# A change to a kernel

A Trainium2 kernel in Tile. Each change is traced through the code before it is run; then its result is given, and at the end why.

## The inputs

From the reference program:

~~~python
D_MODEL = 1024
BATCH = 1
SEQ = 512
DEPTH = 2
CHUNK = 64
QBLK = 128
POOL_WINDOWS = (2, 4, 8, 16)
POOL_GROUP = D_MODEL // 8
POOL_WIDTH = POOL_GROUP * len(POOL_WINDOWS)
DSA_HEADS = 8
DSA_HEAD_DIM = D_MODEL // 16
DSA_WIDTH = DSA_HEADS * DSA_HEAD_DIM
KV_RANK = D_MODEL // 8
IDX_HEADS = 4
IDX_DIM = D_MODEL // 16
TOPK_MAX = 256
MIX_WIDTH = POOL_WIDTH + DSA_WIDTH
EVEN_SPLITS = (POOL_WIDTH,
               POOL_WIDTH + DSA_WIDTH,
               POOL_WIDTH + DSA_WIDTH + KV_RANK,
               POOL_WIDTH + DSA_WIDTH + KV_RANK + IDX_HEADS * IDX_DIM,
               POOL_WIDTH + DSA_WIDTH + KV_RANK + IDX_HEADS * IDX_DIM + IDX_DIM)
EVEN_IN = EVEN_SPLITS[-1] + IDX_HEADS
GDN_HEADS = 8
GDN_HEAD_DIM = D_MODEL // GDN_HEADS
GDN_WIDTH = GDN_HEADS * GDN_HEAD_DIM
SHORT_CONV = 4
ODD_SPLITS = (3 * GDN_WIDTH, 4 * GDN_WIDTH, 4 * GDN_WIDTH + GDN_HEADS)
ODD_IN = 4 * GDN_WIDTH + 2 * GDN_HEADS
D_FF = (8 * D_MODEL // 3) // 128 * 128
FFN_CONV = 3
~~~

The reference program's inputs, by name, type and shape:

~~~text
x: float32 [1, 512, 1024]
c: float32 [1, 1024]
e_mod_w: float32 [1, 1024, 3072]
e_mod_b: float32 [1, 3072]
e_w_in: float32 [1, 1024, 1476]
e_pool_w: float32 [1, 4, 128, 128]
e_pool_scale: float32 [1, 512]
e_kv_norm: float32 [1, 128]
e_w_uk: float32 [1, 8, 128, 64]
e_w_uv: float32 [1, 8, 128, 64]
e_w_out: float32 [1, 1024, 1024]
e_ln_g: float32 [1, 1024]
e_ln_b: float32 [1, 1024]
o_mod_w: float32 [1, 1024, 3072]
o_mod_b: float32 [1, 3072]
o_w_in: float32 [1, 1024, 4112]
o_conv_w: float32 [1, 4, 3072]
o_a_log: float32 [1, 8]
o_dt_bias: float32 [1, 8]
o_out_norm: float32 [1, 128]
o_w_out: float32 [1, 1024, 1024]
o_ln_g: float32 [1, 1024]
o_ln_b: float32 [1, 1024]
f_mod_w: float32 [2, 1024, 3072]
f_mod_b: float32 [2, 3072]
f_w_up: float32 [2, 1024, 5376]
f_conv_w: float32 [2, 3, 5376]
f_conv_b: float32 [2, 5376]
f_w_down: float32 [2, 2688, 1024]
f_ln_g: float32 [2, 1024]
f_ln_b: float32 [2, 1024]
~~~

## The kernel

This version passes the check below. Parts that the changes do not touch are left out, as marked.

~~~python
import math
from contextlib import ExitStack
import concourse.bass as bass
import concourse.tile as tile
from concourse import bass_utils, mybir
from concourse.masks import make_identity, make_lower_triangular, make_upper_triangular
from concourse._compat import with_exitstack
F32 = mybir.dt.float32
F32R = mybir.dt.float32r
AF = mybir.ActivationFunctionType
ALU = mybir.AluOpType
P = 128
S = 512
D = 1024
NB = S // P
KC = D // P
DFF = 2688
NF = DFF // P
ALPHA = 4.0 ** 0.25
LN_EPS = 1e-5
RMS_EPS = 1e-6
class Trunk:
    def __init__(self, ctx, tc, a, out, subs):
        self.tc, self.nc, self.a, self.out, self.subs = tc, tc.nc, a, out, subs
        pool = lambda name, **k: ctx.enter_context(tc.tile_pool(name=name, **k))
# ... lines 26 to 28 left out
        self.psum = pool("psum", bufs=5, space=bass.MemoryType.PSUM)
        self.dram = pool("scratch", bufs=1, space=bass.MemoryType.DRAM)
        self.uid = 0
        self.gens = []
    def nm(self, s):
        self.uid += 1
        return f"{s}_{self.uid}"
    def go(self, gen, rate=1):
        self.gens.append((gen, rate))
    def pump(self, n=1):
        for _ in range(n):
            for item in list(self.gens):
                for _ in range(item[1]):
                    if next(item[0], self) is self:
                        self.gens.remove(item)
                        break
    def drain(self):
        while self.gens:
            self.pump()
    BUFS = {"wr": 3, "wh": 5, "wl": 5, "h4": 8, "g4": 14, "t": 4, "c": 5, "sub": 1, "x": 4, "xn": 2, "gate": 1, "mr": 2, "acc": 1}
    def b(self, tag, shape, dt=F32):
        return self.big.tile(shape, dt, tag=tag, name=self.nm(tag), bufs=self.BUFS[tag])
    def s(self, shape, tag, dt=F32, bufs=2):
        return self.sm.tile(shape, dt, tag=tag, name=self.nm(tag), bufs=bufs)
    def ps(self, tag="chain"):
        return self.psum.tile([P, 512], F32, tag=tag, name=self.nm(tag), bufs={"main": 4, "chain": 3, "side": 1}[tag])
    def split(self, src, shape, htag, ltag, lo_eng=None):
        nc = self.nc
        hi, lo = self.b(htag, shape, F32R), self.b(ltag, shape, F32R)
        nc.scalar.activation(hi, src, AF.Copy)
        (lo_eng or nc.vector).tensor_tensor(lo, src, hi.bitcast(F32), op=ALU.subtract)
        return hi, lo
    def mm3(self, ps, l, r, start, stop):
        mm = self.nc.tensor.matmul
        mm(ps, l[0], r[0], start=start, stop=False)
        mm(ps, l[0], r[1], start=False, stop=False)
        mm(ps, l[1], r[0], start=False, stop=stop)
    def load_w(self, src, c0, n=P, lo_eng=None):
        raw = self.b("wr", [P, KC, n])
        self.nc.sync.dma_start(raw, src[:, c0:c0 + n].rearrange("(k p) n -> p k n", p=P))
        return self.split(raw, [P, KC, n], "wh", "wl", lo_eng)
    def load_rows(self, src, r0, tags=("wh", "wl")):
        raw = self.b("wr", [P, D])
        self.nc.sync.dma_start(raw, src[r0:r0 + P, :])
        return self.split(raw, [P, D], *tags)
    FIRST = 4
    def tiles(self, kind):
        if kind == "f":
            return [(n * P, P) for f in range(NF) for n in (f, NF + f)]
        if kind == "o":
            return [(4 * D, 16)] + [(b + n * P, P) for b in (D, 2 * D, 0, 3 * D) for n in range(8)]
        return [(1152, P), (1280, P), (1408, 68), (1024, P)] + [(512 + j * P, P) for j in range(4)] + [(j * P, P) for j in (3, 2, 1, 0)]
    def prefetch(self, i):
        self.pre = []
        if i < len(self.subs):
            kind, l = self.subs[i]
            src = self.a[{"e": "e_w_in", "o": "o_w_in", "f": "f_w_up"}[kind]][l]
            self.pre = [self.load_w(src, *t) for t in self.tiles(kind)[:self.FIRST]]
    def proj(self, ps, w, h, cols=slice(0, S), ks=range(KC)):
        for k in ks:
            self.mm3(ps[:, cols], [t[:, k, :] for t in w], [t[k // 2][:, k % 2, cols] for t in h], k == 0, k == KC - 1)
    def projs(self, src, tiles, h, start=None, lo_eng=None):
        nc = self.nc
        first = self.FIRST
        ws, pss = [], []
        if start is None:
            ws = self.pre
            pss = [self.ps("main") for _ in ws]
            for half in (slice(0, S // 2), slice(S // 2, S)):
                for t, w, p in zip(tiles, ws, pss):
                    self.proj(p[:t[1]], w, h, half)
        else:
            done = [0] * first
            for b in range(4):
                next(start)
                for t in tiles[len(ws):min(first, len(ws) + 2)]:
                    ws.append(self.load_w(src, *t, nc.gpsimd))
                    pss.append(self.ps("main"))
                for n, (t, w, p) in enumerate(zip(tiles, ws, pss)):
                    self.proj(p[:t[1]], w, h, ks=range(done[n], 2 * b + 2))
                    done[n] = 2 * b + 2
        AHEAD = 2
        ahead = [self.load_w(src, *t, lo_eng) for t in tiles[first:first + AHEAD]]
        for t, p in zip(tiles, pss):
            yield p[:t[1]]
        for n in range(first, len(tiles)):
            m = tiles[n][1]
            p = self.ps("main")
            self.proj(p[:m], ahead.pop(0), h)
            if n + AHEAD < len(tiles):
                ahead.append(self.load_w(src, *tiles[n + AHEAD], lo_eng))
            yield p[:m]
    def load_x(self, tb):
        t = self.b("x", [P, D])
        self.nc.sync.dma_start(t, self.a["x"][0, tb * P:(tb + 1) * P, :])
        return t
    def columns(self, parts, name):
        nc = self.nc
        st = self.s([P, P], "stage")
        nc.gpsimd.memset(st, 0.0)
        r = 0
        for ap, n in parts:
            nc.scalar.dma_start(st[r:r + n, :], ap)
            r += n
        p = self.ps()
        nc.tensor.transpose(p[:, :P], st, self.ident)
        o = self.const.tile([P, r], F32, name=name)
        nc.vector.tensor_copy(o[:, :r], p[:, :r])
        return o
    def setup(self):
        nc, a, c = self.nc, self.a, self.const
        self.xs = []
        for tb in range(NB):
            self.xs.append(self.load_x(tb))
        self.ident = c.tile([P, P], F32, name="ident")
        make_identity(nc, self.ident)
        self.junk = c.tile([P, P], F32, name="junk")
        self.ones = c.tile([P, P], F32, name="ones")
        nc.vector.memset(self.ones, 1.0)
        self.mhalf = c.tile([P, 32], F32, name="mhalf")
        nc.vector.memset(self.mhalf, -0.5)
        self.cs = self.columns([(a["c"][0].rearrange("(k p) -> k p", p=P), KC)], "cs")
        nc.scalar.activation(self.cs[:, :KC], self.cs[:, :KC], AF.Silu)
        parts = []
        for i, (kind, l) in enumerate(self.subs):
            parts.append((a[kind + "_mod_b"][l, 0:2 * D].rearrange("(r p) -> r p", p=P), 16))
            parts.append((a[kind + "_ln_g"][l].rearrange("(r p) -> r p", p=P), 8))
            parts.append((a[kind + "_ln_b"][l].rearrange("(r p) -> r p", p=P), 8))
        self.pc = self.columns(parts, "pc")
    def mod_acc(self, i, j):
        nc = self.nc
        kind, l = self.subs[i]
        w = self.a[kind + "_mod_w"][l]
        acc = self.b("acc", [P, D])
        for k in range(KC):
            for q in range(2):
                part = acc[:, q * 512:(q + 1) * 512]
                raw = self.b("mr", [P, 512])
                nc.sync.dma_start(raw, w[k * P:(k + 1) * P, j * D + q * 512:j * D + (q + 1) * 512])
                if self.mod_off_dve:
                    r = part if k == 0 else raw
                    nc.scalar.activation(r, raw, AF.Copy, scale=self.cs[:, k:k + 1])
                    if k:
                        nc.gpsimd.tensor_tensor(part, part, r, op=ALU.add)
                elif k == 0:
                    nc.vector.tensor_scalar(part, raw, self.cs[:, 0:1], None, op0=ALU.mult)
                else:
                    nc.vector.scalar_tensor_tensor(part, raw, self.cs[:, k:k + 1], part, op0=ALU.mult, op1=ALU.add)
            yield
        return acc
    def mod_cols(self, i, j):
        nc = self.nc
        acc = yield from self.mod_acc(i, j)
        o = self.s([P, KC], f"modc{j}")
        for q in range(2):
            self.sum_rows(acc[:, q * 512:(q + 1) * 512], o[:, 4 * q:4 * q + 4])
            yield
        nc.vector.tensor_tensor(o, o, self.pc[:, 32 * i + 8 * j:32 * i + 8 * j + 8], op=ALU.add)
        return o
    def sum_rows(self, acc, out, tag="side"):
        n = out.shape[1]
        p = self.ps(tag)
        for k in range(n):
            self.nc.tensor.transpose(p[:, k * P:(k + 1) * P], acc[:, k * P:(k + 1) * P], self.ident)
        self.nc.vector.tensor_reduce(out, p[:, :n * P].rearrange("p (k n) -> p k n", n=P), op=ALU.add, axis=mybir.AxisListType.X)
    def mod_gb(self, i):
        nc = self.nc
        sc = yield from self.mod_cols(i, 1)
        sh = yield from self.mod_cols(i, 0)
        G = self.s([P, KC], "G")
        nc.vector.tensor_scalar(G, sc, 1.0, None, op0=ALU.add)
        B = sh
        if i > 0:
            c0 = 32 * (i - 1) + 16
            B = self.s([P, KC], "B")
            nc.vector.tensor_tensor(B, self.pc[:, c0 + 8:c0 + 16], G, op=ALU.mult)
            nc.vector.tensor_tensor(B, B, sh, op=ALU.add)
            nc.vector.tensor_tensor(G, G, self.pc[:, c0:c0 + 8], op=ALU.mult)
        self.GB = (G, B)
    def mod_gate(self, i):
        nc = self.nc
        kind, l = self.subs[i]
        row = self.b("xn", [1, D])
        nc.scalar.dma_start(row, self.a[kind + "_mod_b"][l:l + 1, 2 * D:3 * D])
        acc = yield from self.mod_acc(i, 2)
        nc.gpsimd.tensor_tensor(acc[0:1, :], acc[0:1, :], row, op=ALU.add)
        g = self.b("gate", [P, D])
        for h in range(2):
            p = self.ps("side")
            nc.tensor.matmul(p, self.ones, acc[:, h * 512:(h + 1) * 512], start=True, stop=True)
            nc.scalar.activation(g[:, h * 512:(h + 1) * 512], p, AF.Copy)
        self.gate = g
    def side(self, i):
        yield from self.affine(i)
        yield from self.mod_gate(i)
        if i + 1 < len(self.subs):
            yield from self.mod_gb(i + 1)
    def new_h(self):
        return ([self.b("h4", [P, 2, S], F32R) for _ in range(4)], [self.b("h4", [P, 2, S], F32R) for _ in range(4)])
    def make_h(self, tb, xn, h):
        nc = self.nc
        G, B = self.GB
# ... lines 231 to 242 left out
    def start(self, h):
        nc = self.nc
        kind, l = self.subs[0]
        w = self.a[kind + "_mod_w"][l]
        for b in range(4):
            col = []
            for j in (1, 0):
                accs = []
                for q in range(2):
                    raw = self.b("g4", [P, 4, 256])
                    c0 = j * D + b * 256
                    nc.sync.dma_start(raw, w[q * 512:(q + 1) * 512, c0:c0 + 256].rearrange("(k p) n -> p k n", p=P))
                    off_dve = (j, q) == (0, 1)
                    if q == 0 or off_dve:
                        acc = self.b("c", [P, 256])
                        accs.append(acc)
                    for k in range(4):
                        c = self.cs[:, 4 * q + k:4 * q + k + 1]
                        first = k == 0 and (q == 0 or off_dve)
                        if off_dve:
                            r = acc if first else self.b("c", [P, 256])
                            nc.scalar.activation(r, raw[:, k, :], AF.Copy, scale=c)
                            if not first:
                                nc.gpsimd.tensor_tensor(acc, acc, r, op=ALU.add)
                        elif first:
                            nc.vector.tensor_scalar(acc, raw[:, k, :], c, None, op0=ALU.mult)
                        else:
                            nc.vector.scalar_tensor_tensor(acc, raw[:, k, :], c, acc, op0=ALU.mult, op1=ALU.add)
                for other in accs[:-1]:
                    nc.vector.tensor_tensor(acc, acc, other, op=ALU.add)
                o = self.s([P, 2], f"sc{j}")
                self.sum_rows(acc, o, "chain")
                nc.vector.scalar_tensor_tensor(o, o, float(j), self.pc[:, 8 * j + 2 * b:8 * j + 2 * b + 2], op0=ALU.add, op1=ALU.add)
                col.append(o)
            for k in range(2):
                p = self.ps()
                for tb in range(NB):
                    nc.tensor.transpose(p[:, tb * P:(tb + 1) * P], self.xs[tb][:, (2 * b + k) * P:(2 * b + k + 1) * P], self.ident)
                t = self.b("t", [P, S])
                nc.scalar.activation(t, p, AF.Identity, scale=col[0][:, k:k + 1], bias=col[1][:, k:k + 1])
                hi, lo = h[0][b][:, k, :], h[1][b][:, k, :]
                nc.scalar.activation(hi, t, AF.Copy)
                nc.vector.tensor_tensor(lo, t, hi.bitcast(F32), op=ALU.subtract)
            yield
    def epilogue(self, i, tb, pair, h):
# ... lines 288 to 299 left out
        nc.vector.bn_aggr(mv, st)
        r = self.s([P, 1], "rstd")
        nc.vector.tensor_scalar(r, mv[:, 1:2], LN_EPS, None, op0=ALU.add)
        nc.gpsimd.tensor_tensor(r, r, self.mhalf[:, 0:1], op=ALU.pow)
        if h is not None:
            nc.vector.tensor_scalar(x, x, mv[:, 0:1], r, op0=ALU.subtract, op1=ALU.mult)
            self.make_h(tb, x, h)
        else:
            for q, c in enumerate(halves):
                nc.vector.scalar_tensor_tensor(x[:, c], x[:, c], mv[:, 0:1], self.lng[:, c], op0=ALU.subtract, op1=ALU.mult)
                nc.vector.scalar_tensor_tensor(x[:, c], x[:, c], r, self.lnb[:, c], op0=ALU.mult, op1=ALU.add)
                nc.sync.dma_start(self.out[0, tb * P:(tb + 1) * P, c], x[:, c])
    def load_ln(self, i, *tags):
        kind, l = self.subs[i]
        self.lng, self.lnb = (self.b(t, [P, D]) for t in tags)
        for t, n in ((self.lng, "_ln_g"), (self.lnb, "_ln_b")):
            self.nc.sync.dma_start(t, self.a[kind + n][l:l + 1, :].partition_broadcast(P))
    def affine(self, i):
        if i > 0:
            self.load_ln(i - 1, "gate", "acc")
            for x in self.xs:
                self.nc.gpsimd.tensor_tensor(x, x, self.lng, op=ALU.mult)
                yield
                self.nc.gpsimd.tensor_tensor(x, x, self.lnb, op=ALU.add)
                yield
    def ffn(self, i, l, h):
        nc, a = self.nc, self.a
        cw = self.columns([(a["f_conv_w"][l].rearrange("k (n p) -> (k n) p", p=P), 3 * 2 * NF)], f"cw{i}")
        cb = self.columns([(a["f_conv_b"][l].rearrange("(n p) -> n p", p=P), 2 * NF)], f"cb{i}")
        self.go(self.side(i), 2)
        gs = [self.b("g4", [P, 2, S]) for _ in range((NF + 1) // 2)]
        av = []
        tiles = self.tiles("f")
        for (c0, _), p in zip(tiles, self.projs(a["f_w_up"][l], tiles, h, self.begin)):
            n = c0 // P
            t = self.b("t", [P, S])
            nc.scalar.activation(t, p, AF.Identity, bias=cb[:, n:n + 1], scale=cw[:, 4 * NF + n:4 * NF + n + 1])
            for k in (1, 2):
                nc.vector.scalar_tensor_tensor(t[:, k:], p[:, :S - k], cw[:, 2 * NF * (2 - k) + n:2 * NF * (2 - k) + n + 1],
# ... lines 339 to 348 left out
        pss = [[self.ps(("chain", "side", "main")[max(0, 2 * tb + q - 2) if 2 * tb + q < 4 else 2]) for q in range(2)] for tb in range(NB)]
        LAST = 5
# ... lines 351 to 367 left out
        for tb in range(NB):
# ... lines 369 to 371 left out
            self.epilogue(i, tb, pss[tb], hn)
        return hn
    def run(self):
        self.setup()
        h = self.new_h()
        for i, (kind, l) in enumerate(self.subs):
            self.begin = self.start(h) if i == 0 else None
            self.mod_off_dve = kind == "e"
            h = {"e": self.even, "o": self.odd, "f": self.ffn}[kind](i, l, h)
    def out_proj(self, i, wsrc, lhs):
        kept = self.BUFS["wh"]
        pss = {}
        def mms(tb, q, f, start, stop):
            self.mm3(pss[tb][q], lhs(tb, f), [t[:, q * 512:(q + 1) * 512] for t in w[f]], start, stop)
        w = [self.load_rows(wsrc, f * P) for f in range(2)]
        for tb in (0, 1):
# ... lines 388 to 399 left out
        for tb in (0, 1):
            self.epilogue(i, tb, pss[tb], hn)
        order = [*range(KC - kept, KC), *again]
        for tb in (2, 3):
            pss[tb] = [self.ps("main") for _ in range(2)]
            for f in order:
                for q in range(2):
                    mms(tb, q, f, f == order[0], f == order[-1])
            if tb == 3:
                self.prefetch(i + 1)
            self.epilogue(i, tb, pss[tb], hn)
    def even(self, i, l, h):
        nc, a = self.nc, self.a
        mm, tr = nc.tensor.matmul, nc.tensor.transpose
        NEG = -1e30
        PAD = 16
# ... lines 416 to 490 left out
        qT = [self.b("g4", [P, 2, S]) for _ in range(2)]
# ... lines 492 to 584 left out
        for tb in (0, 1):
# ... lines 586 to 588 left out
        first = self.out_proj(i, a["e_w_out"][l], lambda tb, f: [t[f // 2][:, f % 2, tb * P:(tb + 1) * P] for t in (yh, yl)])
# ... lines 590 to 598 left out
        self.xs = [self.load_x(tb) for tb in range(NB)]
        for _ in first:
            pass
        return self.hn
    def odd(self, i, l, h):
        nc, a = self.nc, self.a
        win = a["o_w_in"][l]
        H = 8
        mm, tr = nc.tensor.matmul, nc.tensor.transpose
        def k1(name, n=P):
            return self.s([P, n], name, bufs=1)
        def bc(ap, n):
            return ap.unsqueeze(2).to_broadcast([P, ap.shape[1], n])
        def over(ap, m):
            return ap.unsqueeze(1).to_broadcast([P, m, ap.shape[1]])
        up, low, inc, off32 = k1("up"), k1("low"), k1("inc"), k1("off32")
# ... lines 615 to 625 left out
        NH = NB * H
        z, e = k1("z", 64), k1("e", 64)
        beta, t1, t2, t3, g = (k1(n, NH) for n in ("beta", "t1", "t2", "t3", "g"))
        ex = k1("ex", 3 * NH)
        eg, er, el = ex[:, :NH], ex[:, NH:2 * NH], ex[:, 2 * NH:]
        ssk, ssq = k1("ssk", NH), k1("ssq", NH)
        rk, c2, br2, rb, fq = (k1(n, NH) for n in ("rk", "c2", "br2", "rb", "fq"))
        hcol = lambda t, hd: t.rearrange("p (t h) -> p t h", h=H)[:, :, hd]
        th = lambda t: t.rearrange("p (t h) -> p t h", h=H)
        v4 = lambda p: p.rearrange("p (t s) -> p t s", s=P)
        pc = lambda t, n: t[:, n * P:(n + 1) * P]
        dram = lambda name, shape: self.dram.tile(shape, F32, name=name)
        dec_d, a_d, x_d = dram("dec_d", [H, P, S]), dram("a_d", [H, NB, P, P]), dram("x_d", [NB, NH, 32, 32])
        vb_d, og_d, kd_d, at_d = (dram(n, [NB, P, D]) for n in ("vb_d", "og_d", "kd_d", "at_d"))
        put = lambda d, hd, t: nc.sync.dma_start(d[:, :, hd * P:(hd + 1) * P].rearrange("t p d -> p t d"), t)
        def scalars(p):
            ba = self.b("c", [16, S])
            nc.scalar.activation(ba, p, AF.Copy)
            p = self.ps()
            for tb in range(NB):
                tr(p[:, 16 * tb:16 * tb + 16], ba[:, tb * P:(tb + 1) * P], self.ident[:16, :16])
            p4 = p[:, :64].rearrange("p (t x h) -> p t x h", x=2, h=H)
            z4 = z.rearrange("p (x t h) -> p t x h", x=2, h=H)
            nc.vector.tensor_copy(z4[:, :, 0, :], p4[:, :, 0, :])
            nc.vector.tensor_tensor(z4[:, :, 1, :], p4[:, :, 1, :], over(dtb, NB), op=ALU.add)
            bz, az, be, ae = z[:, :NH], z[:, NH:], e[:, :NH], e[:, NH:]
            nc.vector.scalar_tensor_tensor(e, z, -1.0, z, op0=ALU.mult, op1=ALU.min)
            nc.scalar.activation(e, e, AF.Exp)
            nc.scalar.activation(alg, alg, AF.Exp)
            nc.vector.tensor_scalar(t1, ae, 2.0, None, op0=ALU.add)
            nc.vector.reciprocal(t1, t1)
            nc.vector.tensor_tensor(t1, t1, ae, op=ALU.mult)
            nc.vector.tensor_tensor(t2, t1, t1, op=ALU.mult)
            nc.vector.tensor_scalar(t3, t2, 1.0 / 17, None, op0=ALU.mult)
            for n in (15, 13, 11, 9, 7, 5, 3):
                nc.vector.scalar_tensor_tensor(t3, t3, 1.0 / n, t2, op0=ALU.add, op1=ALU.mult)
            nc.vector.scalar_tensor_tensor(t3, t3, 1.0, t1, op0=ALU.add, op1=ALU.mult)
            nc.vector.tensor_scalar(az, az, 0.0, None, op0=ALU.max)
            nc.vector.scalar_tensor_tensor(t3, t3, 2.0, az, op0=ALU.mult, op1=ALU.add)
            nc.vector.scalar_tensor_tensor(th(g), th(t3), -1.0, over(alg, NB), op0=ALU.mult, op1=ALU.mult)
            p = self.ps()
            for n, m in enumerate((up, low, self.ones)):
                mm(p[:, NH * n:NH * n + NH], m, g, start=True, stop=True)
            nc.scalar.activation(ex, p[:, :3 * NH], AF.Exp)
            nc.vector.tensor_scalar(t1, bz, 0.0, None, op0=ALU.is_ge)
            nc.vector.tensor_tensor(beta, t1, be, op=ALU.max)
            nc.vector.tensor_scalar(t1, be, 1.0, None, op0=ALU.add)
            nc.vector.reciprocal(t1, t1)
            nc.vector.tensor_tensor(beta, beta, t1, op=ALU.mult)
        def decays():
            for hd in range(H):
                gl = self.b("c", [P, NB, P])
                nc.vector.tensor_tensor(gl, over(low, NB), bc(hcol(g, hd), P), op=ALU.mult)
                yield
                p = self.ps()
                mm(p, up, gl, start=True, stop=True)
                dec = self.b("c", [P, NB, P])
                nc.scalar.activation(dec, v4(p), AF.Exp)
                nc.gpsimd.tensor_tensor(dec, dec, over(inc, NB), op=ALU.mult)
                nc.sync.dma_start(dec_d[hd], dec)
        def conv_silu(c0, p, out):
            n = c0 // P
            t = self.b("t", [P, S])
            nc.scalar.activation(t, p, AF.Identity, scale=cw[:, 72 + n:73 + n])
            for k in (1, 2, 3):
                nc.vector.scalar_tensor_tensor(t[:, k:], p[:, :S - k], cw[:, 24 * (3 - k) + n:24 * (3 - k) + n + 1], t[:, k:], op0=ALU.mult, op1=ALU.add)
            nc.scalar.activation(out, t, AF.Silu)
        def tok_major(src):
            p = self.ps()
            for tb in range(NB):
                tr(pc(p, tb), pc(src, tb), self.ident)
            return p
        def sumsq(p, ss, hd):
            for tb in range(NB):
                nc.scalar.activation(self.junk, pc(p, tb), AF.Square, accum_out=ss[:, tb * H + hd:tb * H + hd + 1])
        kT = [self.b("g4", [P, 2, S]) for _ in range(4)]
        kh = lambda hd: kT[hd // 2][:, hd % 2, :]
        qT = [self.b("g4", [P, 2, S]) for _ in range(4)]
        qh = lambda hd: qT[hd // 2][:, hd % 2, :]
        def k_chain(hd):
            yield
            p = tok_major(kh(hd))
            sumsq(p, ssk, hd)
            rsqrt(rk, ssk, hd)
            kd = self.b("c", [P, NB, P])
            nc.vector.tensor_tensor(kd, v4(p), bc(hcol(er, hd), P), op=ALU.mult)
            put(kd_d, hd, kd)
        def rsqrt(out, ss, hd):
            nc.vector.tensor_scalar(hcol(out, hd), hcol(ss, hd), RMS_EPS, None, op0=ALU.add)
            nc.gpsimd.tensor_tensor(hcol(out, hd), hcol(out, hd), self.mhalf[:, :NB], op=ALU.pow)
        def k_scalars():
            nc.vector.tensor_tensor(rb, rk, beta, op=ALU.mult)
            nc.vector.tensor_tensor(br2, rb, rk, op=ALU.mult)
            nc.vector.scalar_tensor_tensor(c2, br2, -1.0, eg, op0=ALU.mult, op1=ALU.mult)
        def load_dec(hd):
            dec = self.b("c", [P, NB, P])
            nc.sync.dma_start(dec, dec_d[hd])
            return dec
        def v_chain(hd, v):
            yield
            p = tok_major(v)
            vb = self.b("c", [P, NB, P])
            nc.vector.tensor_tensor(vb, v4(p), bc(hcol(rb, hd), P), op=ALU.mult)
            put(vb_d, hd, vb)
        def q_chain(hd):
            dec = load_dec(hd)
            yield
            sumsq(tok_major(qh(hd)), ssq, hd)
            rsqrt(fq, ssq, hd)
            p = self.ps()
            for tb in range(NB):
                mm(pc(p, tb), pc(qh(hd), tb), pc(kh(hd), tb), start=True, stop=True)
            at = self.b("c", [P, NB, P])
            nc.vector.tensor_tensor(at, v4(p), dec, op=ALU.mult)
            yield
            p = self.ps()
            for tb in range(NB):
                tr(pc(p, tb), at[:, tb, :], self.ident)
            atT = self.b("c", [P, NB, P])
            nc.scalar.activation(atT, v4(p), AF.Copy)
            put(at_d, hd, atT)
        def gate_chain(hd, gt):
            yield
            p = tok_major(gt)
            og = self.b("c", [P, NB, P])
            nc.vector.tensor_tensor(og, v4(p), over(onb, NB), op=ALU.mult)
            put(og_d, hd, og)
        def make_a():
            for hd in range(H):
                dec = load_dec(hd)
                p = self.ps()
                A = self.b("c", [P, NB, P])
                for tb in range(NB):
                    mm(pc(p, tb), pc(kh(hd), tb), pc(kh(hd), tb), start=True, stop=True)
                    nc.vector.scalar_tensor_tensor(A[:, tb, :], pc(p, tb), br2[:, tb * H + hd:tb * H + hd + 1], dec[:, tb, :], op0=ALU.mult, op1=ALU.mult)
                nc.sync.dma_start(a_d[hd].rearrange("t c s -> c t s"), A)
                yield
            ad = a_d.rearrange("h t c s -> (h t) c s")
            As = self.b("xn", [P, 32, 32])
            Xs = self.b("xn", [P, 32, 32])
            for q in range(NB):
                r = slice(32 * q, 32 * q + 32)
                nc.sync.dma_start(As[r], ad[:, r, r])
            nc.vector.memset(Xs, 0.0)
            nc.vector.memset(Xs.rearrange("p i j -> p (i j)")[:, ::33], 1.0)
            for j in range(31):
                n, m = 31 - j, j + 1
                t = self.b("sub", [P, 256])
                tv = t[:, :n * m].rearrange("p (i k) -> p i k", k=m)
                nc.vector.tensor_tensor(tv, As[:, j + 1:, j:j + 1].to_broadcast([P, n, m]), Xs[:, j:j + 1, :m].to_broadcast([P, n, m]), op=ALU.mult)
                nc.vector.tensor_tensor(Xs[:, j + 1:, :m], Xs[:, j + 1:, :m], tv, op=ALU.subtract)
                if j % 6 == 5:
                    yield
            nc.sync.dma_start(x_d.rearrange("q b i j -> (q b) i j"), Xs)
        Yt = [self.b("g4", [P, 2, NB, P]) for _ in range(4)]
        Y = lambda hd: Yt[hd // 2][:, hd % 2, :, :]
        def y_chain(hd):
            X, A = self.b("c", [P, NB, P]), self.b("c", [P, NB, P])
            nc.gpsimd.memset(X, 0.0)
            for q in range(NB):
                r = slice(32 * q, 32 * q + 32)
                nc.sync.dma_start(X[r, :, r], x_d[q, hd * NB:(hd + 1) * NB].rearrange("b i j -> i b j"))
            nc.sync.dma_start(A, a_d[hd].rearrange("t c s -> c t s"))
            yield
            B5 = self.b("c", [P, NB, P])
            nc.gpsimd.tensor_tensor(B5, A, over(off32, NB), op=ALU.mult)
            p = self.ps()
            for tb in range(NB):
                tr(pc(p, tb), X[:, tb, :], self.ident)
            y = Y(hd)
            nc.scalar.activation(y, v4(p), AF.Copy)
            yield
            p = self.ps()
            for tb in range(NB):
                mm(pc(p, tb), B5[:, tb, :], y[:, tb, :], start=True, stop=True)
            s1 = self.b("c", [P, NB, P])
            nc.scalar.activation(s1, v4(p), AF.Copy)
            yield
            p = self.ps()
            for tb in range(NB):
                mm(pc(p, tb), X[:, tb, :], s1[:, tb, :], start=True, stop=True)
            nc.vector.tensor_tensor(y, y, v4(p), op=ALU.subtract)
            yield
            p, p2 = self.ps(), self.ps()
            c64 = lambda p, tb: p[:64, tb * 64:(tb + 1) * 64]
            w64 = lambda p: p[:64, :256].rearrange("p (t s) -> p t s", s=64)
            for tb in range(NB):
                tr(c64(p, tb), y[:64, tb, :64], self.ident[:64, :64])
                mm(c64(p2, tb), A[64:, tb, :64], y[64:, tb, 64:], start=True, stop=True)
            x64 = self.b("c", [64, 2, NB, 64])
            nc.scalar.activation(x64[:, 0], w64(p), AF.Copy)
            nc.scalar.activation(x64[:, 1], w64(p2), AF.Copy, scale=-1.0)
            yield
            p = self.ps()
            for tb in range(NB):
                mm(c64(p, tb), x64[:, 0, tb, :], x64[:, 1, tb, :], start=True, stop=True)
            nc.scalar.activation(y[:64, :, 64:], w64(p), AF.Copy)
        out = self.projs(win, self.tiles("o"), h, self.begin, nc.gpsimd)
        scalars(next(out))
        self.go(decays())
        self.go(self.side(i))
        for hd in range(H):
            conv_silu(D + hd * P, next(out), kh(hd))
            self.go(k_chain(hd))
            self.pump()
        for hd in range(H):
            v = self.b("t", [P, S])
            conv_silu(2 * D + hd * P, next(out), v)
            self.go(v_chain(hd, v))
            self.pump()
            if hd == 0:
                k_scalars()
                self.go(make_a(), 2)
        for hd in range(H):
            conv_silu(hd * P, next(out), qh(hd))
            self.go(q_chain(hd))
            self.pump()
        for hd in range(H):
            gt = self.b("t", [P, S])
            nc.scalar.activation(gt, next(out), AF.Silu)
            self.go(gate_chain(hd, gt))
            self.go(y_chain(hd), 2)
            self.pump()
            if hd == 1:
                nc.vector.tensor_scalar(fq, fq, P ** -0.5, None, op0=ALU.mult)
        self.drain()
        state = self.b("acc", [P, H, P])
        ys = {}
        def load(d, tag, tb):
            t = self.b(tag, [P, H, P])
            nc.sync.dma_start(t, d[tb].rearrange("p (h d) -> p h d", d=P))
            return t
        def step(tb, grp, vb, kd, at):
            late = tb >= 2
            ps = lambda: self.ps("chain" if late else "main")
# ... lines 861 to 922 left out
        first = self.out_proj(i, a["o_w_out"][l], lambda tb, f: [t[:, f, :] for t in ys[tb]])
# ... lines 924 to 926 left out
        for tb in range(NB):
# ... lines 928 to 940 left out
        for _ in first:
            pass
        return self.hn
_INS = ["x", "c", "e_mod_w", "e_mod_b", "e_w_in", "e_pool_w", "e_pool_scale", "e_kv_norm", "e_w_uk", "e_w_uv", "e_w_out",
        "e_ln_g", "e_ln_b", "o_mod_w", "o_mod_b", "o_w_in", "o_conv_w", "o_a_log", "o_dt_bias", "o_out_norm", "o_w_out",
        "o_ln_g", "o_ln_b", "f_mod_w", "f_mod_b", "f_w_up", "f_conv_w", "f_conv_b", "f_w_down", "f_ln_g", "f_ln_b"]
@with_exitstack
def trunk_kernel(ctx: ExitStack, tc: tile.TileContext, a, out, subs=(("e", 0), ("f", 0), ("o", 0), ("f", 1))):
    Trunk(ctx, tc, a, out, subs).run()
def kernel(**inputs):
# ... lines 951 to 955 left out
    for name in _INS:
        arr = _np.ascontiguousarray(inputs[name])
        arrays[f"in_{name}_dram"] = arr
        aps[name] = nc.dram_tensor(f"in_{name}_dram", arr.shape, mybir.dt.from_np(arr.dtype), kind="ExternalInput").ap()
    out = nc.dram_tensor("out_0_dram", (1, S, D), F32, kind="ExternalOutput").ap()
    with tile.TileContext(nc) as tc:
        trunk_kernel(tc, aps, out)
    r = _run(nc, [arrays], core_ids=[0])
    return r.results[0]["out_0_dram"]
~~~

## The check

Each version is built for the chip and then run in the instruction-level simulator with its race detector on. The run must end, and the outputs must be finite and agree with the reference within bounds. A version can fail by a data race, a semaphore race, a deadlock, NaN or inf, wrong values, a read of memory that it has not written, or a refusal by the build. The simulator fills memory that was never written with NaN and refuses most reads of bytes that still belong to an earlier tile. Tile gives a tile its slot at its first write; tiles of one tag take their slots in the order in which the code first writes them, while other ready work may be reordered; a deadlock over slots is found when the kernel is built.

## Change 1, to the kernel above

~~~diff
--- before.py
+++ after.py
@@ -33,6 +33,8 @@
     def nm(self, s):
         self.uid += 1
         return f"{s}_{self.uid}"
+    def after(self, inst, prev):
+        self.tc.add_manual_dep(inst.ins, prev.ins.name, mybir.DependencyInfo(mybir.DependencyClass.NoSync, mybir.DependencyReason.DATA), reason="order")
     def go(self, gen, rate=1):
         self.gens.append((gen, rate))
     def pump(self, n=1):
@@ -76,7 +78,7 @@
         if kind == "f":
             return [(n * P, P) for f in range(NF) for n in (f, NF + f)]
         if kind == "o":
-            return [(4 * D, 16)] + [(b + n * P, P) for b in (D, 2 * D, 0, 3 * D) for n in range(8)]
+            return [(4 * D, 16)] + [(b + n * P, P) for b in (D, 0, 2 * D, 3 * D) for n in range(8)]
         return [(1152, P), (1280, P), (1408, 68), (1024, P)] + [(512 + j * P, P) for j in range(4)] + [(j * P, P) for j in (3, 2, 1, 0)]
     def prefetch(self, i):
         self.pre = []
@@ -137,9 +139,7 @@
         return o
     def setup(self):
         nc, a, c = self.nc, self.a, self.const
-        self.xs = []
-        for tb in range(NB):
-            self.xs.append(self.load_x(tb))
+        self.xs = [self.b("x", [P, D]) for _ in range(NB)]
         self.ident = c.tile([P, P], F32, name="ident")
         make_identity(nc, self.ident)
         self.junk = c.tile([P, P], F32, name="junk")
@@ -149,6 +149,10 @@
         nc.vector.memset(self.mhalf, -0.5)
         self.cs = self.columns([(a["c"][0].rearrange("(k p) -> k p", p=P), KC)], "cs")
         nc.scalar.activation(self.cs[:, :KC], self.cs[:, :KC], AF.Silu)
+        kind, l = self.subs[0]
+        self.pc0 = self.columns([(a[kind + "_mod_b"][l, 0:2 * D].rearrange("(r p) -> r p", p=P), 16)], "pc0")
+    def params(self):
+        a = self.a
         parts = []
         for i, (kind, l) in enumerate(self.subs):
             parts.append((a[kind + "_mod_b"][l, 0:2 * D].rearrange("(r p) -> r p", p=P), 16))
@@ -159,21 +163,24 @@
         nc = self.nc
         kind, l = self.subs[i]
         w = self.a[kind + "_mod_w"][l]
+        kind = self.kind
         acc = self.b("acc", [P, D])
         for k in range(KC):
-            for q in range(2):
-                part = acc[:, q * 512:(q + 1) * 512]
-                raw = self.b("mr", [P, 512])
-                nc.sync.dma_start(raw, w[k * P:(k + 1) * P, j * D + q * 512:j * D + (q + 1) * 512])
+            c = self.cs[:, k:k + 1]
+            n = D if kind == "f" else 512
+            for q in range(D // n):
+                part = acc[:, q * n:(q + 1) * n]
+                raw = self.b("g4" if kind == "f" else "mr", [P, n])
+                nc.sync.dma_start(raw, w[k * P:(k + 1) * P, j * D + q * n:j * D + (q + 1) * n])
                 if self.mod_off_dve:
                     r = part if k == 0 else raw
-                    nc.scalar.activation(r, raw, AF.Copy, scale=self.cs[:, k:k + 1])
+                    nc.scalar.activation(r, raw, AF.Copy, scale=c)
                     if k:
                         nc.gpsimd.tensor_tensor(part, part, r, op=ALU.add)
                 elif k == 0:
-                    nc.vector.tensor_scalar(part, raw, self.cs[:, 0:1], None, op0=ALU.mult)
+                    nc.vector.tensor_scalar(part, raw, c, None, op0=ALU.mult)
                 else:
-                    nc.vector.scalar_tensor_tensor(part, raw, self.cs[:, k:k + 1], part, op0=ALU.mult, op1=ALU.add)
+                    nc.vector.scalar_tensor_tensor(part, raw, c, part, op0=ALU.mult, op1=ALU.add)
             yield
         return acc
     def mod_cols(self, i, j):
@@ -208,10 +215,11 @@
     def mod_gate(self, i):
         nc = self.nc
         kind, l = self.subs[i]
-        row = self.b("xn", [1, D])
-        nc.scalar.dma_start(row, self.a[kind + "_mod_b"][l:l + 1, 2 * D:3 * D])
         acc = yield from self.mod_acc(i, 2)
-        nc.gpsimd.tensor_tensor(acc[0:1, :], acc[0:1, :], row, op=ALU.add)
+        for q in range(2):
+            row, part = self.b("mr", [1, 512]), acc[0:1, q * 512:(q + 1) * 512]
+            nc.scalar.dma_start(row, self.a[kind + "_mod_b"][l:l + 1, 2 * D + q * 512:2 * D + (q + 1) * 512])
+            nc.gpsimd.tensor_tensor(part, part, row, op=ALU.add)
         g = self.b("gate", [P, D])
         for h in range(2):
             p = self.ps("side")
@@ -219,6 +227,8 @@
             nc.scalar.activation(g[:, h * 512:(h + 1) * 512], p, AF.Copy)
         self.gate = g
     def side(self, i):
+        if i == 0:
+            self.params()
         yield from self.affine(i)
         yield from self.mod_gate(i)
         if i + 1 < len(self.subs):
@@ -245,6 +255,9 @@
         kind, l = self.subs[0]
         w = self.a[kind + "_mod_w"][l]
         for b in range(4):
+            for tb, x in enumerate(self.xs):
+                c = slice(b * 256, (b + 1) * 256)
+                nc.sync.dma_start(x[:, c], self.a["x"][0, tb * P:(tb + 1) * P, c])
             col = []
             for j in (1, 0):
                 accs = []
@@ -272,7 +285,7 @@
                     nc.vector.tensor_tensor(acc, acc, other, op=ALU.add)
                 o = self.s([P, 2], f"sc{j}")
                 self.sum_rows(acc, o, "chain")
-                nc.vector.scalar_tensor_tensor(o, o, float(j), self.pc[:, 8 * j + 2 * b:8 * j + 2 * b + 2], op0=ALU.add, op1=ALU.add)
+                nc.vector.scalar_tensor_tensor(o, o, float(j), self.pc0[:, 8 * j + 2 * b:8 * j + 2 * b + 2], op0=ALU.add, op1=ALU.add)
                 col.append(o)
             for k in range(2):
                 p = self.ps()
@@ -300,7 +313,7 @@
         nc.vector.bn_aggr(mv, st)
         r = self.s([P, 1], "rstd")
         nc.vector.tensor_scalar(r, mv[:, 1:2], LN_EPS, None, op0=ALU.add)
-        nc.gpsimd.tensor_tensor(r, r, self.mhalf[:, 0:1], op=ALU.pow)
+        self.pow = nc.gpsimd.tensor_tensor(r, r, self.mhalf[:, 0:1], op=ALU.pow)
         if h is not None:
             nc.vector.tensor_scalar(x, x, mv[:, 0:1], r, op0=ALU.subtract, op1=ALU.mult)
             self.make_h(tb, x, h)
@@ -317,8 +330,10 @@
     def affine(self, i):
         if i > 0:
             self.load_ln(i - 1, "gate", "acc")
-            for x in self.xs:
-                self.nc.gpsimd.tensor_tensor(x, x, self.lng, op=ALU.mult)
+            for n, x in enumerate(self.xs):
+                inst = self.nc.gpsimd.tensor_tensor(x, x, self.lng, op=ALU.mult)
+                if n == 0:
+                    self.after(inst, self.pow)
                 yield
                 self.nc.gpsimd.tensor_tensor(x, x, self.lnb, op=ALU.add)
                 yield
@@ -326,8 +341,8 @@
         nc, a = self.nc, self.a
         cw = self.columns([(a["f_conv_w"][l].rearrange("k (n p) -> (k n) p", p=P), 3 * 2 * NF)], f"cw{i}")
         cb = self.columns([(a["f_conv_b"][l].rearrange("(n p) -> n p", p=P), 2 * NF)], f"cb{i}")
+        gs = [self.b("g4", [P, 2, S]) for _ in range((NF + 1) // 2)]
         self.go(self.side(i), 2)
-        gs = [self.b("g4", [P, 2, S]) for _ in range((NF + 1) // 2)]
         av = []
         tiles = self.tiles("f")
         for (c0, _), p in zip(tiles, self.projs(a["f_w_up"][l], tiles, h, self.begin)):
@@ -376,6 +391,7 @@
         h = self.new_h()
         for i, (kind, l) in enumerate(self.subs):
             self.begin = self.start(h) if i == 0 else None
+            self.kind = kind
             self.mod_off_dve = kind == "e"
             h = {"e": self.even, "o": self.odd, "f": self.ffn}[kind](i, l, h)
     def out_proj(self, i, wsrc, lhs):
@@ -635,7 +651,7 @@
         v4 = lambda p: p.rearrange("p (t s) -> p t s", s=P)
         pc = lambda t, n: t[:, n * P:(n + 1) * P]
         dram = lambda name, shape: self.dram.tile(shape, F32, name=name)
-        dec_d, a_d, x_d = dram("dec_d", [H, P, S]), dram("a_d", [H, NB, P, P]), dram("x_d", [NB, NH, 32, 32])
+        a_d, x_d = dram("a_d", [H, NB, P, P]), dram("x_d", [NB, NH, 32, 32])
         vb_d, og_d, kd_d, at_d = (dram(n, [NB, P, D]) for n in ("vb_d", "og_d", "kd_d", "at_d"))
         put = lambda d, hd, t: nc.sync.dma_start(d[:, :, hd * P:(hd + 1) * P].rearrange("t p d -> p t d"), t)
         def scalars(p):
@@ -676,20 +692,17 @@
             for hd in range(H):
                 gl = self.b("c", [P, NB, P])
                 nc.vector.tensor_tensor(gl, over(low, NB), bc(hcol(g, hd), P), op=ALU.mult)
-                yield
                 p = self.ps()
                 mm(p, up, gl, start=True, stop=True)
-                dec = self.b("c", [P, NB, P])
-                nc.scalar.activation(dec, v4(p), AF.Exp)
-                nc.gpsimd.tensor_tensor(dec, dec, over(inc, NB), op=ALU.mult)
-                nc.sync.dma_start(dec_d[hd], dec)
+                self.exp = nc.scalar.activation(dec(hd), v4(p), AF.Exp)
+                nc.gpsimd.tensor_tensor(dec(hd), dec(hd), over(inc, NB), op=ALU.mult)
         def conv_silu(c0, p, out):
             n = c0 // P
             t = self.b("t", [P, S])
             nc.scalar.activation(t, p, AF.Identity, scale=cw[:, 72 + n:73 + n])
             for k in (1, 2, 3):
                 nc.vector.scalar_tensor_tensor(t[:, k:], p[:, :S - k], cw[:, 24 * (3 - k) + n:24 * (3 - k) + n + 1], t[:, k:], op0=ALU.mult, op1=ALU.add)
-            nc.scalar.activation(out, t, AF.Silu)
+            self.after(nc.scalar.activation(out, t, AF.Silu), self.exp)
         def tok_major(src):
             p = self.ps()
             for tb in range(NB):
@@ -698,10 +711,12 @@
         def sumsq(p, ss, hd):
             for tb in range(NB):
                 nc.scalar.activation(self.junk, pc(p, tb), AF.Square, accum_out=ss[:, tb * H + hd:tb * H + hd + 1])
-        kT = [self.b("g4", [P, 2, S]) for _ in range(4)]
-        kh = lambda hd: kT[hd // 2][:, hd % 2, :]
-        qT = [self.b("g4", [P, 2, S]) for _ in range(4)]
-        qh = lambda hd: qT[hd // 2][:, hd % 2, :]
+        pairs = lambda n: [self.b("g4", [P, 2, NB, P]) for _ in range(n)]
+        one = lambda t, hd: t[hd // 2][:, hd % 2, :, :]
+        row = lambda t: t.rearrange("p t s -> p (t s)")
+        kT, dect, At, qT, Yt = pairs(4), pairs(4), pairs(4), [], []
+        kh, qh = lambda hd: row(one(kT, hd)), lambda hd: row(one(qT, hd))
+        dec, A, Y = lambda hd: one(dect, hd), lambda hd: one(At, hd), lambda hd: one(Yt, hd)
         def k_chain(hd):
             yield
             p = tok_major(kh(hd))
@@ -710,17 +725,17 @@
             kd = self.b("c", [P, NB, P])
             nc.vector.tensor_tensor(kd, v4(p), bc(hcol(er, hd), P), op=ALU.mult)
             put(kd_d, hd, kd)
+            nc.vector.tensor_tensor(hcol(rb, hd), hcol(rk, hd), hcol(beta, hd), op=ALU.mult)
+            nc.vector.tensor_tensor(hcol(br2, hd), hcol(rb, hd), hcol(rk, hd), op=ALU.mult)
+            yield
+            p = self.ps()
+            for tb in range(NB):
+                mm(pc(p, tb), pc(kh(hd), tb), pc(kh(hd), tb), start=True, stop=True)
+                nc.vector.scalar_tensor_tensor(A(hd)[:, tb, :], pc(p, tb), br2[:, tb * H + hd:tb * H + hd + 1], dec(hd)[:, tb, :], op0=ALU.mult, op1=ALU.mult)
+            nc.sync.dma_start(a_d[hd].rearrange("t c s -> c t s"), A(hd))
         def rsqrt(out, ss, hd):
             nc.vector.tensor_scalar(hcol(out, hd), hcol(ss, hd), RMS_EPS, None, op0=ALU.add)
             nc.gpsimd.tensor_tensor(hcol(out, hd), hcol(out, hd), self.mhalf[:, :NB], op=ALU.pow)
-        def k_scalars():
-            nc.vector.tensor_tensor(rb, rk, beta, op=ALU.mult)
-            nc.vector.tensor_tensor(br2, rb, rk, op=ALU.mult)
-            nc.vector.scalar_tensor_tensor(c2, br2, -1.0, eg, op0=ALU.mult, op1=ALU.mult)
-        def load_dec(hd):
-            dec = self.b("c", [P, NB, P])
-            nc.sync.dma_start(dec, dec_d[hd])
-            return dec
         def v_chain(hd, v):
             yield
             p = tok_major(v)
@@ -728,7 +743,6 @@
             nc.vector.tensor_tensor(vb, v4(p), bc(hcol(rb, hd), P), op=ALU.mult)
             put(vb_d, hd, vb)
         def q_chain(hd):
-            dec = load_dec(hd)
             yield
             sumsq(tok_major(qh(hd)), ssq, hd)
             rsqrt(fq, ssq, hd)
@@ -736,7 +750,7 @@
             for tb in range(NB):
                 mm(pc(p, tb), pc(qh(hd), tb), pc(kh(hd), tb), start=True, stop=True)
             at = self.b("c", [P, NB, P])
-            nc.vector.tensor_tensor(at, v4(p), dec, op=ALU.mult)
+            nc.vector.tensor_tensor(at, v4(p), dec(hd), op=ALU.mult)
             yield
             p = self.ps()
             for tb in range(NB):
@@ -750,16 +764,7 @@
             og = self.b("c", [P, NB, P])
             nc.vector.tensor_tensor(og, v4(p), over(onb, NB), op=ALU.mult)
             put(og_d, hd, og)
-        def make_a():
-            for hd in range(H):
-                dec = load_dec(hd)
-                p = self.ps()
-                A = self.b("c", [P, NB, P])
-                for tb in range(NB):
-                    mm(pc(p, tb), pc(kh(hd), tb), pc(kh(hd), tb), start=True, stop=True)
-                    nc.vector.scalar_tensor_tensor(A[:, tb, :], pc(p, tb), br2[:, tb * H + hd:tb * H + hd + 1], dec[:, tb, :], op0=ALU.mult, op1=ALU.mult)
-                nc.sync.dma_start(a_d[hd].rearrange("t c s -> c t s"), A)
-                yield
+        def invert():
             ad = a_d.rearrange("h t c s -> (h t) c s")
             As = self.b("xn", [P, 32, 32])
             Xs = self.b("xn", [P, 32, 32])
@@ -777,15 +782,15 @@
                 if j % 6 == 5:
                     yield
             nc.sync.dma_start(x_d.rearrange("q b i j -> (q b) i j"), Xs)
-        Yt = [self.b("g4", [P, 2, NB, P]) for _ in range(4)]
-        Y = lambda hd: Yt[hd // 2][:, hd % 2, :, :]
+        Xt = []
         def y_chain(hd):
-            X, A = self.b("c", [P, NB, P]), self.b("c", [P, NB, P])
-            nc.gpsimd.memset(X, 0.0)
+            if hd % 2 == 0:
+                Xt.append(self.b("xn", [P, 2, NB, P]))
+                nc.gpsimd.memset(Xt[-1], 0.0)
+            X, A = one(Xt, hd), one(At, hd)
             for q in range(NB):
                 r = slice(32 * q, 32 * q + 32)
                 nc.sync.dma_start(X[r, :, r], x_d[q, hd * NB:(hd + 1) * NB].rearrange("b i j -> i b j"))
-            nc.sync.dma_start(A, a_d[hd].rearrange("t c s -> c t s"))
             yield
             B5 = self.b("c", [P, NB, P])
             nc.gpsimd.tensor_tensor(B5, A, over(off32, NB), op=ALU.mult)
@@ -820,34 +825,42 @@
             for tb in range(NB):
                 mm(c64(p, tb), x64[:, 0, tb, :], x64[:, 1, tb, :], start=True, stop=True)
             nc.scalar.activation(y[:64, :, 64:], w64(p), AF.Copy)
-        out = self.projs(win, self.tiles("o"), h, self.begin, nc.gpsimd)
+        out = self.projs(win, self.tiles("o"), h, self.begin)
         scalars(next(out))
-        self.go(decays())
-        self.go(self.side(i))
+        decays()
         for hd in range(H):
             conv_silu(D + hd * P, next(out), kh(hd))
             self.go(k_chain(hd))
             self.pump()
+        self.go(self.side(i))
+        for hd in range(H):
+            if hd % 2 == 0:
+                qT += pairs(1)
+            conv_silu(hd * P, next(out), qh(hd))
+            self.go(q_chain(hd))
+            self.pump()
+            if hd == 1:
+                self.go(invert())
+        nc.vector.tensor_scalar(fq, fq, P ** -0.5, None, op0=ALU.mult)
+        nc.vector.scalar_tensor_tensor(c2, br2, -1.0, eg, op0=ALU.mult, op1=ALU.mult)
         for hd in range(H):
             v = self.b("t", [P, S])
             conv_silu(2 * D + hd * P, next(out), v)
             self.go(v_chain(hd, v))
-            self.pump()
-            if hd == 0:
-                k_scalars()
-                self.go(make_a(), 2)
-        for hd in range(H):
-            conv_silu(hd * P, next(out), qh(hd))
-            self.go(q_chain(hd))
+            if hd >= 4:
+                if hd % 2 == 0:
+                    Yt += pairs(1)
+                self.go(y_chain(hd - 4))
             self.pump()
         for hd in range(H):
             gt = self.b("t", [P, S])
             nc.scalar.activation(gt, next(out), AF.Silu)
             self.go(gate_chain(hd, gt))
-            self.go(y_chain(hd), 2)
+            if hd < 4:
+                if hd % 2 == 0:
+                    Yt += pairs(1)
+                self.go(y_chain(hd + 4))
             self.pump()
-            if hd == 1:
-                nc.vector.tensor_scalar(fq, fq, P ** -0.5, None, op0=ALU.mult)
         self.drain()
         state = self.b("acc", [P, H, P])
         ys = {}
@@ -958,7 +971,7 @@
         arrays[f"in_{name}_dram"] = arr
         aps[name] = nc.dram_tensor(f"in_{name}_dram", arr.shape, mybir.dt.from_np(arr.dtype), kind="ExternalInput").ap()
     out = nc.dram_tensor("out_0_dram", (1, S, D), F32, kind="ExternalOutput").ap()
-    with tile.TileContext(nc) as tc:
+    with tile.TileContext(nc, schedule_with_timeline_sim=True) as tc:
         trunk_kernel(tc, aps, out)
     r = _run(nc, [arrays], core_ids=[0])
     return r.results[0]["out_0_dram"]
~~~

### Trace

1. Hunks in order.
- `after`: NoSync edge helper.
- `tiles("o")`: order k, q, v, gate.
- `setup`: `xs` allocated without loads; new `pc0`; `pc` moves to `params`.
- `mod_acc`: for kind "f", raw is [P,1024] in tag g4; otherwise "mr".
- `mod_gate`: bias row in two "mr" tiles, after `mod_acc`.
- `side`: `params()` when i == 0.
- `start`: x loaded in 256-column pieces; reads `pc0`.
- `epilogue`/`affine`: `self.pow` edge on GpSimd.
- `ffn`: `gs` line moved above `go`.
- `run`: `self.kind`.
- `odd`: `dec_d` removed; dec, A in g4 pairs; `decays` loses its `yield`; Silu ordered after `self.exp`; A, rb, br2 move into `k_chain`; `invert`; X in "xn" pairs; main loops reordered; `fq` scale and `c2` moved.
- `TileContext` gets `schedule_with_timeline_sim=True`.

2. x in `start`. Trip b writes columns b*256:(b+1)*256 and the transposes read columns (2b+k)*128, k = 0, 1: b=0 reads 0:256, b=3 reads 768:1024. Each lies inside that trip's load. Four "x" tiles, four slots. `pc0` has 16 columns, the index `8*j + 2*b` reaches 14:16 at j=1, b=3. In range, written in `setup`.

3. `pc` in `params`. The first printed reader is `mod_cols` inside `mod_gb(i + 1)`, later in the same `side(0)` generator. Where `even` starts `side(0)` and what `make_h` reads are left out.

4. `mod_gate`, `affine`. Each `row` is written by DMA and read once by GpSimd, SBUF only, partition 0. `self.pow` is set by the previous sublayer's `epilogue`, and `after` is only called for i > 0. The edge points backwards in trace order, so it adds no cycle among the dependency edges.

5. g4 in `ffn`. `gs` is (21+1)//2 = 11 tiles, all live to the down projection; 14 − 11 = 3 slots remain for raw. Each raw is [P,1024] fp32 = 4 KiB, equal to [P,2,512], and is released after one VectorE read. The writes of `gs` are left out; the printed lines show no shortage. For `ffn` at i=1, `side(1)` calls `mod_gb(2)` with `self.kind` "f", n = 1024, `part` is the whole `acc`: shapes agree.

6. `decays()` and `self.exp`. It is now a plain function, called before the k loop, so `self.exp` exists at the first `conv_silu`. `dec(hd)` is written for hd 0..7 before any reader. First-write order in g4: dect0..3, then kT0, and At0 in `k_chain(0)`.

7. `k_chain` timing. `go` then `pump` in the same trip: the first `next` stops at the opening `yield`. Chain hd thus runs stage 1 (tok_major, rsqrt, rb, br2) in trip hd+1 and stage 2 (A, `a_d[hd]`) in trip hd+2, counting pumps across loops. `k_chain(6)` stage 2 falls in q trip 0, `k_chain(7)` stage 1 in q trip 0 and stage 2 in q trip 1. `self.go(invert())` comes after the pump of q trip 1, and its first step runs in q trip 2. All eight `a_d[hd]` are traced by then; Tile orders the DRAM read after them.

8. `c2`. It follows the q loop; `br2` for hd 7 was written in q trip 0, `eg` in `scalars`. Fully written.

9. `fq` scale. New line after the q loop: `nc.vector.tensor_scalar(fq, fq, P ** -0.5, None, op0=ALU.mult)` reads all NH = 32 columns. Who writes them first? Only `rsqrt(fq, ssq, hd)` in `q_chain`, which now begins `yield`, then `sumsq(...)`, `rsqrt(fq, ssq, hd)`. Trip 0: `go(q_chain(0))`, pump stops at `yield`. Trip 1: `rsqrt` for hd 0. Trip 4: hd 3. Trip 7: hd 6, while `q_chain(7)` only reaches its first `yield`. The loop ends with no further pump or drain. So the scale is traced before `rsqrt(fq, ssq, 7)`, which runs in v trip 0. `hcol(fq, 7)` is columns 7, 15, 23, 31, and nothing printed writes them earlier: `fq` comes from `k1("fq", NH)`, a fresh "sm" tile with bufs=1 and its own tag. The earlier version scaled in gate trip 1, after the pumps of gate trips 0 and 1, so hd 7 was written. Tile takes dependencies from trace order: the scale reads columns 7, 15, 23, 31 first, then `rsqrt` overwrites them as a write after read. This holds on every schedule.

10. Consequence of step 9. The scale reads four never-written columns on 128 partitions. Tag "fq" is used only by the one odd sublayer, so these bytes were either never written, which the simulator fills with NaN, or belong to an earlier tile, which it refuses. If the read passes, NaN × 128^-0.5 lands in those columns and `rsqrt` replaces it with finite values (`tensor_scalar(hcol(out, hd), hcol(ss, hd), RMS_EPS ...)` reads `ss`, not `out`). Head 7 then lacks the factor 0.0884, about 11.3 times too large in q. The readers of `fq` (in `out_norm`) are left out; a per-head RMS norm would hide much of such a scale apart from eps, so wrong values are not certain. The unwritten read comes first in any case.

11. g4 slots in `odd`. Live after the k loop: dect 4, kT 4, At 4 = 12. qT0 (q trip 0) 13, qT1 (trip 2) 14. qT2 (trip 4) needs a release: kT0 and dect0 are last read by `q_chain(0)` and `q_chain(1)` stage 1, in trips 1 and 2, so both are free. qT3 (trip 6): kT1, dect1 freed in trip 4. Yt tiles come from v trip 4 on, after kT, dect and qT0.. readers in `q_chain`; At and any qT still read in `step` total at most 8, plus 4 Yt = 12 ≤ 14. `side` uses "mr" here since kind is "o". No deadlock in the printed lines.

12. `invert` and "xn". Yields at j = 5, 11, 17, 23, 29: pumps in q trips 2..6, and the `x_d` store in trip 7. `y_chain(0)` starts in v trip 4, after it. As, Xs take both "xn" slots and are released after that store; `row` no longer uses "xn". Xt is [P,2,4,128] fp32 = 4 KiB, as before. Xt0 at v trip 4, Xt1 at trip 6, Xt2 at gate trip 0. Xt0's last reader is `y_chain(1)` stage 4, started v trip 5, traced in gate trip 0 ahead of `y_chain(4)` in the generator list. Xt2's memset is therefore traced after it. `Xt` and `Yt` indices hd//2 exist when used: Yt grows at v trips 4, 6 and gate trips 0, 2.

13. `v_chain` reads `rb` per head, all written by q trip 0. Tile order k, q, v, gate matches the loops' `c0` values. The new `TileContext` option is something the Trainium skill does not say anything about.

14. Weighing. Slots, DRAM order and indices close in steps 2 to 8 and 11 to 13. The fault certain on every schedule is step 9: the `fq` scale reads head 7's columns before their first write. NaN on the way or an unscaled head 7 would follow only if that read is let through. The forecast is a failure by a read of unwritten memory.

Verdict before the run: it reads memory that it has not written, or goes out of bounds (chance of passing: 14 in 100).

### Result

The version read memory that it had not written, or went out of bounds.

~~~text
RuntimeError: Attempt to read data for sbuf tensor fq_1044_5161 (id: 815) accessed memory that's partially uninitialized
~~~

## Trying a fix

Step 9 found this fault: the message's `fq_1044_5161` is the `k1("fq", NH)` tile, partially uninitialized because head 7's columns await v trip 0. The scale must follow `rsqrt(fq, ssq, 7)`; after the v loop it does. `c2` needs no such move.

~~~diff
--- before.py
+++ after.py
@@ -842,5 +842,4 @@
             if hd == 1:
                 self.go(invert())
-        nc.vector.tensor_scalar(fq, fq, P ** -0.5, None, op0=ALU.mult)
         nc.vector.scalar_tensor_tensor(c2, br2, -1.0, eg, op0=ALU.mult, op1=ALU.mult)
         for hd in range(H):
@@ -853,4 +852,5 @@
                 self.go(y_chain(hd - 4))
             self.pump()
+        nc.vector.tensor_scalar(fq, fq, P ** -0.5, None, op0=ALU.mult)
         for hd in range(H):
             gt = self.b("t", [P, S])
~~~

The pump of v trip 0 traces `rsqrt(fq, ssq, 7)`, so the scale after the v loop reads 32 written columns and scales each head once. It allocates no tile and no slot count changes. The readers of `fq` are likely in the left-out part after `drain()`. The remaining risk is a second fault in the parts of `odd` or the last `ffn` that the run had not reached; the printed lines show none. Chance of passing: 88 in 100.

The patched version passed the check.

The run confirms the patch: the scale now reads `fq` after all eight `rsqrt` calls, and no second fault showed; the patched version was not run on a chip. This cures the fault and gives up only the scale's place straight after the q loop. Any place after the pump of v trip 0 and before the readers of `fq` would do, as would a scale per head in `q_chain` after its `rsqrt`. That the readers of `fq` stand after `drain()` was a guess at left-out lines.

## Why change 1 failed

The rule comes from the code and the check: a read traced before the first write of its bytes has no producer to wait for, and the simulator refuses most such reads, as it did this one. In the original kernel the scale stood under `if hd == 1` of the gate loop, two pumps after the q loop, so the last `rsqrt` was traced first. A chip would likely compute wrongly too, since head 7 would miss its factor; the readers of `fq` are left out, so the size of the error is not shown.

The trace in hindsight. Step 9 decided it. Two side points are off and do not touch the verdict. Step 6 puts At0 next after kT0, but kT1 is first written before it, by `conv_silu` in k trip 2, ahead of the pump that runs stage 2 of `k_chain(0)`. Step 11 counts 12 live g4 tiles after the k loop, but At3 is first written by `k_chain(6)` in q trip 0, after qT0, so 11 hold slots at that point; the total of 14 at qT1 stands. The message settles step 10's doubt: the read was refused, not passed on as NaN. The second fault of step 10, head 7 without the factor 0.0884, was not run, and the patched version does not have it, since its scale follows all eight `rsqrt` calls. The first run got as far as the simulator, so the build found no deadlock over slots, as steps 5, 11 and 12 expected, and accepted the option of step 13. Steps 3, 5 and 10 rested partly on left-out lines and said so. Step 11 called `q_chain` the last reader of kT, which is not shown, since the body of `step` is left out; the releases of dect0 and dect1 alone give qT2 and qT3 their slots. The total of 12 with the Yt tiles rests on the same unshown point, since it counts no kT tile.

To carry over. When a change moves a whole-tile operation next to a loop that starts generators, count the pumps and yields to find the trip in which the last generator writes its columns, and check that the operation is traced after it.
